# A change to a kernel

A Trainium2 kernel in Tile. Each change is traced through the code before it is run; then its result is given, and at the end why.

## The inputs

From the reference program:

~~~python
D_MODEL = 1024
BATCH = 1
SEQ = 512
DEPTH = 2
N_MIXERS = 3
MEM_LEN = 256
DA_HEADS = 8
DA_HEAD_DIM = 64
DA_QBLOCK = 128
ROPE_THETA = 10000.0
POOL_WINDOWS = (2, 4, 8, 16)
POOL_GROUPS = len(POOL_WINDOWS)
POOL_GROUP_DIM = D_MODEL // POOL_GROUPS
RET_HEADS = 4
RET_QK_DIM = D_MODEL // RET_HEADS
RET_V_DIM = 2 * RET_QK_DIM
RET_CHUNK = 128
XA_HEADS = 4
XA_HEAD_DIM = D_MODEL // XA_HEADS
D_FF = 2816
DEEPNORM_ALPHA = (2 * DEPTH) ** 0.25
DEEPNORM_BETA = (8 * DEPTH) ** -0.25
LN_EPS = 1e-5
N_DA = len(range(0, DEPTH, N_MIXERS))
N_POOL = len(range(1, DEPTH, N_MIXERS))
N_RET = len(range(2, DEPTH, N_MIXERS))
kernel_name = "hybrid_diffattn_pool_retention_deepnorm"
_drawn_inputs = setup_inputs
def setup_inputs(seed: int = 0) -> dict:
    key = jax.random.key(seed)
    ks = jax.random.split(key, 24)
    f32 = jnp.float32
    D, F = D_MODEL, D_FF
    nrm = lambda k, shape, std: jax.random.normal(k, shape, f32) * std
    x = nrm(ks[0], (BATCH, SEQ, D), 1.0)
    mem = nrm(ks[1], (BATCH, MEM_LEN, D), 1.0)
    offset = jax.random.randint(ks[2], (BATCH, 1), 0, 4096, dtype=jnp.int32)
    positions = (jnp.arange(SEQ, dtype=jnp.int32)[None, :] + offset).astype(jnp.int32)
    ffn_w_in = nrm(ks[3], (DEPTH, 2, D, 2 * F), D ** -0.5)
    ffn_w_out = nrm(ks[4], (DEPTH, 2, F, D), F ** -0.5 * DEEPNORM_BETA)
    ln_g = 1.0 + nrm(ks[5], (DEPTH, 4, D), 0.02)
    ln_b = nrm(ks[6], (DEPTH, 4, D), 0.02)
    da_w_qkv = nrm(ks[7], (N_DA, D, 3 * DA_HEADS * 2 * DA_HEAD_DIM), D ** -0.5)
    da_w_o = nrm(ks[8], (N_DA, DA_HEADS * 2 * DA_HEAD_DIM, D),
                 (DA_HEADS * 2 * DA_HEAD_DIM) ** -0.5 * DEEPNORM_BETA)
    da_lam_q = nrm(ks[9], (N_DA, 2, DA_HEAD_DIM), 0.1)
    da_lam_k = nrm(ks[10], (N_DA, 2, DA_HEAD_DIM), 0.1)
    da_subln_g = 1.0 + nrm(ks[11], (N_DA, 2 * DA_HEAD_DIM), 0.02)
    pool_w = nrm(ks[12], (N_POOL, POOL_GROUPS, POOL_GROUP_DIM, POOL_GROUP_DIM),
                 POOL_GROUP_DIM ** -0.5 * DEEPNORM_BETA)
    pool_b = nrm(ks[13], (N_POOL, POOL_GROUPS, POOL_GROUP_DIM), 0.02)
    pool_scale = 1.0 + nrm(ks[14], (N_POOL, D), 0.02)
    ret_w_qkvg = nrm(ks[15], (N_RET, D, 2 * RET_HEADS * RET_QK_DIM + 2 * RET_HEADS * RET_V_DIM),
                     D ** -0.5)
    ret_w_o = nrm(ks[16], (N_RET, RET_HEADS * RET_V_DIM, D),
                  (RET_HEADS * RET_V_DIM) ** -0.5 * DEEPNORM_BETA)
    xa_wq = nrm(ks[17], (DEPTH, D, D), D ** -0.5)
    xa_wkv = nrm(ks[18], (DEPTH, D, 2 * D), D ** -0.5)
    xa_wo = nrm(ks[19], (DEPTH, D, D), D ** -0.5 * DEEPNORM_BETA)
    return {"x": x, "mem": mem, "positions": positions,
            "ffn_w_in": ffn_w_in, "ffn_w_out": ffn_w_out, "ln_g": ln_g, "ln_b": ln_b,
            "da_w_qkv": da_w_qkv, "da_w_o": da_w_o, "da_lam_q": da_lam_q,
            "da_lam_k": da_lam_k, "da_subln_g": da_subln_g,
            "pool_w": pool_w, "pool_b": pool_b, "pool_scale": pool_scale,
            "ret_w_qkvg": ret_w_qkvg, "ret_w_o": ret_w_o,
            "xa_wq": xa_wq, "xa_wkv": xa_wkv, "xa_wo": xa_wo}
def setup_inputs(seed=0):
    import zlib
    import numpy as np
    out = dict(_drawn_inputs(seed))
    spreads = {}
    factors = {'da_lam_q': 8.0, 'da_subln_g': 23.537, 'pool_b': 4.029, 'pool_scale': 25.197}
    for name, (base, spread) in spreads.items():
        noise = np.random.default_rng([zlib.crc32(name.encode()), seed]).standard_normal(out[name].shape)
        drawn = base * np.exp(spread * noise) if base else spread * noise
        out[name] = __import__('jax').numpy.asarray(drawn.astype(out[name].dtype))
    for name, factor in factors.items():
        out[name] = (out[name] * factor).astype(out[name].dtype)
    return out
~~~

## The kernel

This version passes the check below. Parts that the changes do not touch are left out, as marked.

~~~python
# ... lines 1 to 4 stand in the diff
from concourse import mybir
F32 = mybir.dt.float32
F32R = mybir.dt.float32r
I32 = mybir.dt.int32
AF = mybir.ActivationFunctionType
ALU = mybir.AluOpType
AX = mybir.AxisListType
PSUM = bass.MemoryType.PSUM
P = 128
D = 1024
S = 512
NT = S // P
KC = D // P
DFF = 2816
FC = DFF // P
DEPTH = 2
MEM = 256
ALPHA = (2 * DEPTH) ** 0.25
EPS = 1e-5
DA_H = 8
DA_DK = 64
XA_H = 4
WINDOWS = (2, 4, 8, 16)
# ... lines 28 to 34 stand in the diff
    0x3C23D70A, 0x3BF5B9B0, 0x3BB8449C, 0x3B8A2E77, 0x3B4F3E38, 0x3B1B690D, 0x3AE91528, 0x3AAEC98E,
    0x3A83126F, 0x3A44948C, 0x3A136A16, 0x39DD1725, 0x39A5CB60, 0x3978A815, 0x393A7753, 0x390BD472,
)
def _two_pi_pieces():
# ... lines 39 to 48 left out
def shape_constants():
    p = np.arange(P)
    ident = np.eye(P, dtype=np.float32)
    mask = np.where(p[None, :] > p[:, None], np.float32(NEG), np.float32(0.0)).astype(np.float32)
    quarter, half, e = (p // 32) % 2, (p // 16) % 2, p % 16
    inv = np.array(INV_FREQ_BITS, dtype=np.uint32).view(np.float32)
    rope = np.stack([inv[quarter * 16 + e], np.where(half == 0, -1.0, 1.0)], axis=1).astype(np.float32)
    band = np.zeros((P, 4, 2, BAND), np.float32)
    t = np.arange(BAND)
    for g, w in enumerate(WINDOWS):
        for first in (0, 1):
            cnt = np.minimum(t + 1, w) if first else np.full(BAND, w)
            inside = (t[None, :] >= p[:, None]) & (t[None, :] - p[:, None] < w)
# ... lines 62 to 86 stand in the diff
            raw[:, :, :width], w[:, c0 : c0 + width].rearrange("(k p) n -> p k n", p=P)
        )
        return raw
    def hl(self, shape):
        return (
            self.wp.tile(shape, F32R, tag="wh", name="wh"),
            self.wp.tile(shape, F32R, tag="wl", name="wl"),
        )
    def cols(self, raw, j):
        w = self.hl([P, 8, P])
        self.split(w[0], w[1], raw[:, :, j * P : (j + 1) * P])
        return w
    def cols_rope(self, raw, j):
        nc = self.nc
        w = self.hl([P, 8, P])
        for m in range(2):
            o = slice(m * 64, m * 64 + 64)
            i = slice(j * P + m * 64, j * P + m * 64 + 64)
            src = raw[:, :, i].rearrange("p k (h q e) -> p k q h e", h=2, q=2)
            hi = w[0][:, :, o].rearrange("p k (q h e) -> p k q h e", q=2, h=2)
            lo = w[1][:, :, o].rearrange("p k (q h e) -> p k q h e", q=2, h=2)
            nc.scalar.copy(hi, src)
# ... lines 109 to 114 stand in the diff
            n = min(4, kn - k)
            raw = self.rawp.tile([P, 4, S], F32, tag="raw", name="raw")
            r0 = (k0 + k) * P
            self.nc.sync.dma_start(
                raw[:, :n], w[r0 : r0 + n * P, c0 : c0 + S].rearrange("(k p) n -> p k n", p=P)
            )
            for j in range(0, n, 2):
                t = self.hl([P, 2, S])
                self.split(t[0], t[1], raw[:, j : j + 2])
                got += [(t[0][:, i], t[1][:, i]) for i in range(2)]
        return got
    def xs(self, k, t0=0, t1=S):
        h, j = divmod(k, 4)
        return self.xh[h][:, j, t0:t1], self.xl[h][:, j, t0:t1]
# ... lines 129 to 135 stand in the diff
                    start=k == 0,
                    stop=k == KC - 1,
                )
    def load_gb(self, g, b):
        gt = self.gbp.tile([P, D], F32, tag="g", name="g")
        bt = self.gbp.tile([P, D], F32, tag="b", name="b")
        self.nc.sync.dma_start(gt, g[None, :].to_broadcast([P, D]))
        self.nc.sync.dma_start(bt, b[None, :].to_broadcast([P, D]))
        return gt, bt
# ... lines 145 to 158 left out
    def ln_token(self, t):
        nc, X = self.nc, self.X[t]
# ... lines 161 to 164 left out
        ve = self.smallp.tile([P, 1], F32, tag="ve", name="ve")
        nc.gpsimd.tensor_scalar(ve, mv[:, 1:2], EPS * self.ln_scale**2, None, ALU.add)
        nc.gpsimd.tensor_tensor(rstd, ve, self.mhalf[:, 0:1], ALU.pow)
        for half in range(2):
            c = slice(half * S, (half + 1) * S)
# ... lines 170 to 176 stand in the diff
                nc.sync.dma_start(self.out[t * P : (t + 1) * P, c], X[:, c])
            elif self.make_xt:
                self.turn(t, half)
    def new_xt(self):
        self.xh = [self.xtp.tile([P, 4, S], F32R, tag="xh", name="xh") for _ in range(2)]
        self.xl = [self.xtp.tile([P, 4, S], F32R, tag="xl", name="xl") for _ in range(2)]
    def turn(self, t, half, two_pass=None):
        pt = self.aux("pt").rearrange("p (c n) -> p c n", c=4)
# ... lines 185 to 188 left out
    def transpose4(self, pt, blocks):
        for j, b in enumerate(blocks):
            self.nc.tensor.transpose(pt[:, j], b, self.ident)
    def to_tokens(self, parts, w, k0, kn, first, last, scale):
        nc = self.nc
        for half in range(2):
            c = slice(half * S, (half + 1) * S)
            ws = self.rows(w, k0, kn, half * S)
            for t in range(NT):
                o = slice(t * P, (t + 1) * P)
# ... lines 199 to 205 stand in the diff
                )
                if last:
                    self.ln_half(t, half)
                    if half == 1:
                        self.ln_token(t)
    def ffn(self, layer, j, ln):
        nc = self.nc
        w_in, w_out = self.a["ffn_w_in"][layer, j], self.a["ffn_w_out"][layer, j]
        c = 0
        for n, width in enumerate(FFN_PARTS):
            k0, hs = c, []
            for c in range(k0, k0 + width):
                if c % 2 == 0:
                    raw_g = self.raw_cols(w_in, c * P)
                    raw_u = self.raw_cols(w_in, DFF + c * P)
                wg, wu = self.cols(raw_g, c % 2), self.cols(raw_u, c % 2)
# ... lines 222 to 250 stand in the diff
        M = float(1.5 * 2**23)
        def rounded(dst, src, by):
            V.tensor_scalar(dst, src, float(np.float32(by)), M, ALU.mult, ALU.add)
            V.tensor_scalar(dst, dst, M, None, ALU.subtract)
        def less(m, c):
            V.scalar_tensor_tensor(r, m, -c, r, ALU.mult, ALU.add)
# ... lines 257 to 269 left out
        pi = float(np.nextafter(np.float32(math.pi), np.float32(0.0)))
        V.tensor_scalar(r, r, pi, -pi, ALU.min, ALU.max)
        nc.scalar.activation(Sn, r, AF.Sin, scale=self.rope[:, 1:2])
        V.scalar_tensor_tensor(k, r, -1.0, r, ALU.mult, ALU.max)
        V.tensor_scalar(k, k, -1.0, float(np.float32(math.pi / 2)), ALU.mult, ALU.add)
# ... lines 275 to 449 stand in the diff
                        q = pooled[2 * g + k]
                        self.mm3(
                            ps[:, j * 256 : (j + 1) * 256],
                            (q[0][:, o], q[1][:, o]),
                            wg[2 * g + k],
# ... lines 455 to 465 stand in the diff
        raw = self.rawp.tile([P, 2, D], F32, tag="raw", name="mem")
        nc.sync.dma_start(raw, self.a["mem"][0].rearrange("(m p) d -> p m d", p=P))
        self.memT = []
        for c in range(0, KC, 2):
            pt = self.aux("pt").rearrange("p (c m n) -> p c m n", c=2, m=2)
            for i in range(2):
                for m in range(2):
# ... lines 473 to 513 stand in the diff
                o = slice((tt + i) * P, (tt + i + 1) * P)
                for c in range(2):
                    q = qs[c]
# ... lines 517 to 525 stand in the diff
                nc.scalar.activation(
                    p[:, i], sc[:, i], AF.Exp, bias=mx[:, i : i + 1], accum_out=sm[:, i : i + 1]
                )
# ... lines 529 to 577 stand in the diff
            self.tokp = pool("tok", 1)
            self.xtp = pool("xt", 2)
# ... lines 580 to 591 stand in the diff
                nc.sync.dma_start(self.X[t], a["x"][0, t * P : (t + 1) * P, :])
                if t == 0:
                    self.ident = c([P, P], "ident")
                    nc.sync.dma_start(self.ident, a["ident"])
            self.mhalf = c([P, NT], "mhalf")
            nc.gpsimd.memset(self.mhalf, -0.5)
            self.new_xt()
# ... lines 599 to 623 stand in the diff
        self.rope_tables()
        m = self.tmp("mask", (P, P))
        nc.sync.dma_start(m, a["mask"])
# ... lines 627 to 634 stand in the diff
    "da_lam_q", "da_lam_k", "da_subln_g", "pool_w", "pool_b", "pool_scale",
    "xa_wq", "xa_wkv", "xa_wo",
]
def kernel(**inputs):
    import concourse.bacc as _bacc
# ... lines 640 to 655 left out
~~~

## The check

Each version is built for the chip and then run in the instruction-level simulator with its race detector on. The run must end, and the outputs must be finite and agree with the reference within bounds. A version can fail by a data race, a semaphore race, a deadlock, NaN or inf, wrong values, a read of memory that it has not written, or a refusal by the build. The simulator fills memory that was never written with NaN and refuses most reads of bytes that still belong to an earlier tile. Tile gives a tile its slot at its first write; tiles of one tag take their slots in the order in which the code first writes them, while other ready work may be reordered; a deadlock over slots is found when the kernel is built.

## Change 1, to the kernel above

~~~diff
--- before.py
+++ after.py
@@ -1,4 +1,5 @@
 import math
+from contextlib import ExitStack, contextmanager
 import numpy as np
 import concourse.bass as bass
 import concourse.tile as tile
@@ -28,7 +29,7 @@
 LAM_INIT = 0.8 - 0.6 * math.exp(-0.3 * 0)
 NEG = -float(2.0**100)
 BAND = P + 16
-FFN_PARTS = (8, 8, 6)
+FFN_PARTS = (8, 6, 8)
 INV_FREQ_BITS = (
     0x3F800000, 0x3F3FF911, 0x3F0FF59A, 0x3ED7E89B, 0x3EA1E89B, 0x3E72D423, 0x3E361887, 0x3E088D77,
     0x3DCCCCCD, 0x3D99940D, 0x3D6655C2, 0x3D2CBA15, 0x3D0186E3, 0x3CC2434F, 0x3C91AD39, 0x3C5A7BF2,
@@ -62,25 +63,58 @@
             band[:, g, first, :] = inside * (np.float32(1.0) / cnt.astype(np.float32))[None, :]
             band[:, g, first, :P] -= ident
     return {"ident": ident, "mask": mask, "rope": rope, "band": band}
+WAIT = object()
+def drain(units):
+    for _ in units:
+        pass
 class Trunk:
     def __init__(self, tc, a, out, upto=8):
         self.tc, self.nc, self.a, self.out, self.upto = tc, tc.nc, a, out, upto
+        self.side = []
     def split(self, hi, lo, src):
         self.nc.scalar.copy(hi, src)
         self.nc.vector.tensor_sub(lo, src, hi.bitcast(F32))
-    def big(self, name, shape=(P, S), dtype=F32R):
-        return self.bigp.tile(list(shape), dtype, tag="big", name=name)
+    def split_scaled(self, hi, lo, src, scale):
+        self.nc.scalar.activation(hi, src, AF.Copy, scale=scale)
+        self.nc.vector.scalar_tensor_tensor(
+            lo, src, scale, hi.bitcast(F32), ALU.mult, ALU.subtract
+        )
+    def act(self, tag, shape=(P, S), dtype=F32R):
+        return self.phase.tile(list(shape), dtype, tag=tag, name=tag, bufs=self.bufs[tag])
+    def pair(self, tag, shape=(P, S)):
+        return self.act(tag, shape), self.act(tag, shape)
+    @contextmanager
+    def phase_pool(self, **bufs):
+        with self.tc.tile_pool(name="phase", bufs=1, reuse_waits="tile") as p:
+            self.phase, self.bufs = p, bufs
+            yield
     def mm(self, name):
         return self.mmp.tile([P, S], F32, tag="mm", name=name)
     def aux(self, name):
         return self.auxp.tile([P, S], F32, tag="aux", name=name)
-    def tmp(self, name, shape=(P, S)):
-        return self.tmpp.tile(list(shape), F32, tag="tmp", name=name)
+    def small(self, tag, shape=(P, 2)):
+        return self.smallp.tile(list(shape), F32, tag=tag, name=tag)
+    def tmp(self, tag, shape=(P, S)):
+        return self.act(tag, shape, F32)
     def mm3(self, out, w, x, start, stop):
         mm = self.nc.tensor.matmul
         mm(out, w[0], x[0], start=start, stop=False)
         mm(out, w[0], x[1], start=False, stop=False)
         mm(out, w[1], x[0], start=False, stop=stop)
+        return 3 * max(107, out.shape[-1] * 0.42)
+    def weave(self, main, side, gap):
+        self.clock, credit = 0, 0
+        for ns in main:
+            self.clock += ns
+            credit += ns
+            while credit >= gap:
+                credit = 0 if next(side, WAIT) is WAIT else credit - gap
+        self.clock = float("inf")
+        drain(side)
+    def raw(self, shape, src):
+        t = self.rawp.tile([P] + list(shape), F32, tag="raw", name="raw")
+        self.nc.sync.dma_start(t, src)
+        return t
     def raw_cols(self, w, c0, width=256):
         raw = self.rawp.tile([P, 8, 256], F32, tag="raw", name="raw")
         self.nc.sync.dma_start(
@@ -109,6 +143,13 @@
             for q in range(2):
                 nc.vector.tensor_sub(lo[:, :, q], src[:, :, q], hi[:, :, q].bitcast(F32))
         return w
+    def wide(self, raw):
+        got = []
+        for j in range(0, 8, 4):
+            t = self.hl([P, 4, 256])
+            self.split(t[0], t[1], raw[:, j : j + 4])
+            got += [(t[0][:, i], t[1][:, i]) for i in range(4)]
+        return got
     def rows(self, w, k0, kn, c0):
         got = []
         for k in range(0, kn, 4):
@@ -129,7 +170,7 @@
     def project(self, out, w, parts=((0, S),)):
         for t0, t1 in parts:
             for k in range(KC):
-                self.mm3(
+                yield self.mm3(
                     out[:, t0:t1],
                     (w[0][:, k], w[1][:, k]),
                     self.xs(k, t0, t1),
@@ -170,7 +211,7 @@
             nc.vector.scalar_tensor_tensor(
                 X[:, c], X[:, c], mv[:, 0:1], g[:, c], ALU.subtract, ALU.mult
             )
-            nc.vector.scalar_tensor_tensor(
+            (nc.gpsimd if t < NT - 1 else nc.vector).scalar_tensor_tensor(
                 X[:, c], X[:, c], rstd, b[:, c], ALU.mult, ALU.add
             )
             if self.last_ln:
@@ -199,7 +240,7 @@
                 ps = self.mm("ps")
                 for k in range(kn):
                     h = parts[k]
-                    self.mm3(ps, (h[0][:, o], h[1][:, o]), ws[k], k == 0, k == kn - 1)
+                    yield self.mm3(ps, (h[0][:, o], h[1][:, o]), ws[k], k == 0, k == kn - 1)
                 X = self.X[t][:, c]
                 nc.vector.scalar_tensor_tensor(
                     X, X, scale if first else 1.0, ps, ALU.mult, ALU.add
@@ -222,29 +263,29 @@
                 g, u = self.mm("g"), self.mm("u")
                 if c == 0:
                     for p in ((0, 3 * P), (3 * P, S)):
-                        self.project(g, wg, (p,))
-                        self.project(u, wu, (p,))
+                        drain(self.project(g, wg, (p,)))
+                        drain(self.project(u, wu, (p,)))
                 else:
-                    self.project(g, wg)
-                    self.project(u, wu)
+                    drain(self.project(g, wg))
+                    drain(self.project(u, wu))
                 s = self.tmp("silu")
                 nc.scalar.activation(s, g, AF.Silu)
-                h = self.tmp("h")
+                h = self.tmp("gu")
                 nc.vector.tensor_tensor(h, s, u, ALU.mult)
-                hi, lo = self.big("hh"), self.big("hl")
+                hi, lo = self.pair("h")
                 self.split(hi, lo, h)
                 hs.append((hi, lo))
             c += 1
             last = n == len(FFN_PARTS) - 1
             if last:
                 self.begin_ln(layer, ln, 2.0)
-            self.to_tokens(hs, w_out, k0, width, n == 0, last, 2.0 * ALPHA)
+            drain(self.to_tokens(hs, w_out, k0, width, n == 0, last, 2.0 * ALPHA))
     def rope_tables(self):
         nc = self.nc
         C, Sn = self.ropeC, self.ropeS
-        pi32 = self.tmpp.tile([P, S], I32, tag="tmp", name="pos_i")
+        pi32 = self.act("rope", dtype=I32)
         nc.sync.dma_start(pi32, self.a["positions"].to_broadcast([P, S]))
-        ang, k, kh, r = (self.tmp(n) for n in ("ang", "k", "kh", "r"))
+        ang, k, kh, r = (self.tmp("rope") for _ in range(4))
         V = nc.vector
         V.tensor_copy(ang, pi32)
         V.tensor_scalar(ang, ang, self.rope[:, 0:1], None, ALU.mult)
@@ -275,175 +316,213 @@
         nc.scalar.activation(C, k, AF.Sin)
     def lam(self):
         nc = self.nc
-        lq = self.tmp("lq", (P, 2, DA_DK))
-        lk = self.tmp("lk", (P, 2, DA_DK))
+        lq = self.tmp("p", (P, 2, DA_DK))
+        lk = self.tmp("p", (P, 2, DA_DK))
         nc.sync.dma_start(lq, self.a["da_lam_q"][0][None].to_broadcast([P, 2, DA_DK]))
         nc.sync.dma_start(lk, self.a["da_lam_k"][0][None].to_broadcast([P, 2, DA_DK]))
         nc.vector.tensor_tensor(lq, lq, lk, ALU.mult)
-        d = self.constp.tile([P, 2], F32, name="lam_d")
+        d = self.ropep.tile([P, 2], F32, name="lam_d")
         nc.vector.tensor_reduce(d, lq, AX.X, ALU.add)
         nc.scalar.activation(d, d, AF.Exp)
-        n = self.constp.tile([P, 1], F32, name="nlam")
+        n = self.ropep.tile([P, 1], F32, name="nlam")
         nc.vector.tensor_sub(n, d[:, 0:1], d[:, 1:2])
         nc.vector.tensor_scalar(n, n, LAM_INIT, -1.0, ALU.add, ALU.mult)
         return n
-    def da_values(self, half):
-        ws = self.rows(self.a["da_w_qkv"][0], 0, KC, 2 * D + half * S)
+    def da_values(self, h):
+        raw = self.raw_cols(self.a["da_w_qkv"][0], 2 * D + h * P)
+        ws = self.wide(raw)
         vs = []
-        for t in range(NT):
-            ps = self.mm("v")
-            for k in range(KC):
-                self.mm3(ps, self.xs(k, t * P, (t + 1) * P), ws[k], k == 0, k == KC - 1)
-            v = self.big("vh"), self.big("vl")
+        for t in range(0, NT, 2):
+            ps = self.mm("v").rearrange("p (t n) -> p t n", t=2)
+            for i in range(2):
+                o = (t + i) * P
+                for k in range(KC):
+                    yield self.mm3(ps[:, i], self.xs(k, o, o + P), ws[k], k == 0, k == KC - 1)
+            v = self.pair("v", (P, 2, 256))
             self.split(v[0], v[1], ps)
-            vs.append(v)
+            vs += [(v[0][:, i], v[1][:, i]) for i in range(2)]
         return vs
     def da_rope(self, ps, scale):
         nc = self.nc
-        t1, t2 = self.tmp("t1"), self.tmp("t2")
+        t1, t2 = self.tmp("rt"), self.tmp("rt")
         nc.vector.stream_shuffle(t2, ps, [(i + 16) % 32 for i in range(32)])
-        nc.vector.scalar_tensor_tensor(t1, ps, scale, self.ropeC, ALU.mult, ALU.mult)
-        nc.vector.scalar_tensor_tensor(t2, t2, scale, self.ropeS, ALU.mult, ALU.mult)
-        nc.vector.tensor_tensor(t1, t1, t2, ALU.add)
-        r = self.big("rh"), self.big("rl")
-        self.split(r[0], r[1], t1)
+        nc.vector.tensor_tensor(t1, ps, self.ropeC, ALU.mult)
+        nc.gpsimd.tensor_tensor(t2, t2, self.ropeS, ALU.mult)
+        nc.gpsimd.tensor_tensor(t1, t1, t2, ALU.add)
+        r = self.pair("qk")
+        self.split_scaled(r[0], r[1], t1, scale)
         return r
-    def da_head(self, h, q, k, vs, nlam):
-        nc = self.nc
-        po = self.aux("po").rearrange("p (i e) -> p i e", i=NT)
-        hv = slice((h % 4) * P, (h % 4 + 1) * P)
+    def da_scores(self, st, i):
+        nc = self.nc
+        q, k, n = st["q"], st["k"], (i + 1) * P
+        qi, kn = slice(i * P, n), slice(0, n)
+        mx, sm, cf = self.small("mx"), self.small("sm"), self.small("cf", (P, 1))
+        rc = st["rc"][:, i]
+        sc = [self.aux("sc")[:, :n] for m in range(2)]
+        mm = nc.tensor.matmul
+        for m in range(2):
+            r = slice(m * DA_DK, (m + 1) * DA_DK)
+            mm(sc[m], q[0][r, qi], k[0][r, kn], start=True, stop=False)
+            mm(sc[m], q[0][r, qi], k[1][r, kn], start=False, stop=False)
+            mm(sc[m], q[1][r, qi], k[0][r, kn], start=False, stop=False)
+            mm(sc[m][:, n - P :], self.identr, self.maskr, start=False, stop=True)
+        p = [self.tmp("p")[:, :n] for m in range(2)]
+        for m in range(2):
+            nc.vector.tensor_reduce(mx[:, m : m + 1], sc[m], AX.X, ALU.max, negate=True)
+            nc.scalar.activation(
+                p[m], sc[m], AF.Exp, bias=mx[:, m : m + 1], accum_out=sm[:, m : m + 1]
+            )
+        nc.vector.reciprocal(rc, sm)
+        nc.vector.scalar_tensor_tensor(cf, sm[:, 0:1], self.nlam, rc[:, 1:2], ALU.mult, ALU.mult)
+        nc.vector.scalar_tensor_tensor(p[0], p[1], cf, p[0], ALU.mult, ALU.add)
+        st["p", i] = p[0]
+    def da_turn(self, st, i):
+        pt = self.aux("pt").rearrange("p (c n) -> p c n", c=NT)
+        p = st.pop(("p", i))
+        self.transpose4(pt, [p[:, j * P : (j + 1) * P] for j in range(i + 1)])
+        a = self.pair("a", (P, NT, P))
+        self.split(a[0][:, : i + 1], a[1][:, : i + 1], pt[:, : i + 1])
+        st["a", i] = a
+    def da_out(self, st, i):
+        nc = self.nc
+        if i == 0:
+            st["po"] = self.aux("po").rearrange("p (i e) -> p i e", i=NT)
+        hv = slice((st["h"] % 2) * P, (st["h"] % 2 + 1) * P)
+        a, vs, po = st.pop(("a", i)), st["v"], st["po"]
+        for j in range(i + 1):
+            self.mm3(
+                po[:, i],
+                (a[0][:, j], a[1][:, j]),
+                (vs[j][0][:, hv], vs[j][1][:, hv]),
+                j == 0,
+                j == i,
+            )
+        if i < NT - 1:
+            return
+        o = self.tmp("o", (P, NT, P))
+        sq, f = self.small("sq", (P, NT)), self.small("f", (P, NT))
         for i in range(NT):
-            n = (i + 1) * P
-            qi = slice(i * P, (i + 1) * P)
-            mx = self.smallp.tile([P, 2], F32, tag="mx", name="mx")
-            sm = self.smallp.tile([P, 2], F32, tag="sm", name="sm")
-            scs = [self.aux("sc")[:, :n] for m in range(2)]
-            ps = []
-            for m in range(2):
-                r = slice(m * DA_DK, (m + 1) * DA_DK)
-                kn = slice(0, n)
-                mm = nc.tensor.matmul
-                mm(scs[m], q[0][r, qi], k[0][r, kn], start=True, stop=False)
-                mm(scs[m], q[0][r, qi], k[1][r, kn], start=False, stop=False)
-                mm(scs[m], q[1][r, qi], k[0][r, kn], start=False, stop=False)
-                mm(scs[m][:, n - P :], self.identr, self.maskr, start=False, stop=True)
-            for m in range(2):
-                nc.vector.tensor_reduce(mx[:, m : m + 1], scs[m], AX.X, ALU.max, negate=True)
-            for m in range(2):
-                p = self.tmp("p")[:, :n]
-                nc.scalar.activation(p, scs[m], AF.Exp, bias=mx[:, m : m + 1], accum_out=sm[:, m : m + 1])
-                ps.append(p)
-            rc = self.smallp.tile([P, 2], F32, tag="rc", name="rc")
-            nc.vector.reciprocal(rc, sm)
-            nc.vector.tensor_scalar(ps[1], ps[1], rc[:, 1:2], nlam, ALU.mult, ALU.mult)
-            nc.vector.scalar_tensor_tensor(ps[0], ps[0], rc[:, 0:1], ps[1], ALU.mult, ALU.add)
-            pt = self.aux("pt").rearrange("p (c n) -> p c n", c=NT)
-            self.transpose4(pt, [ps[0][:, j * P : (j + 1) * P] for j in range(i + 1)])
-            ah = self.big("ah").rearrange("p (c n) -> p c n", c=NT)
-            al = self.big("al").rearrange("p (c n) -> p c n", c=NT)
-            self.split(ah[:, : i + 1], al[:, : i + 1], pt[:, : i + 1])
-            for j in range(i + 1):
-                self.mm3(
-                    po[:, i],
-                    (ah[:, j], al[:, j]),
-                    (vs[j][0][:, hv], vs[j][1][:, hv]),
-                    j == 0,
-                    j == i,
-                )
-        sq = self.smallp.tile([P, NT], F32, tag="sq", name="sq")
-        junk = self.tmp("junk").rearrange("p (i e) -> p i e", i=NT)
+            nc.scalar.activation(o[:, i], po[:, i], AF.Square, accum_out=sq[:, i : i + 1])
+        G, r0 = nc.gpsimd, st["rc"][:, :, 0]
+        G.tensor_tensor(f, sq, r0, ALU.mult)
+        G.tensor_tensor(f, f, r0, ALU.mult)
+        G.tensor_scalar(f, f, 1.0 / P, EPS, ALU.mult, ALU.add)
+        G.tensor_tensor(f, f, self.mhalf, ALU.pow)
+        G.tensor_tensor(f, f, r0, ALU.mult)
         for i in range(NT):
-            nc.scalar.activation(junk[:, i], po[:, i], AF.Square, accum_out=sq[:, i : i + 1])
-        ms = self.smallp.tile([P, NT], F32, tag="ms", name="ms")
-        rs = self.smallp.tile([P, NT], F32, tag="rs", name="rs")
-        nc.gpsimd.tensor_scalar(ms, sq, 1.0 / P, EPS, ALU.mult, ALU.add)
-        nc.gpsimd.tensor_tensor(rs, ms, self.mhalf, ALU.pow)
-        o = self.big("o", (P, NT, P), F32)
-        for i in range(NT):
-            nc.vector.scalar_tensor_tensor(
-                o[:, i], po[:, i], rs[:, i : i + 1], self.subg, ALU.mult, ALU.mult
-            )
-        return o
+            nc.scalar.activation(o[:, i], po[:, i], AF.Copy, scale=f[:, i : i + 1])
+        st["o"] = o
+    def da_turn_out(self, st):
+        pt, o = self.aux("pt"), st.pop("o")
+        self.transpose4(pt.rearrange("p (c n) -> p c n", c=NT), [o[:, i] for i in range(NT)])
+        hi, lo = self.pair("oT")
+        self.split_scaled(hi, lo, pt, self.subg)
+        return hi, lo
+    def da_main(self):
+        w, w_o = self.a["da_w_qkv"][0], self.a["da_w_o"][0]
+        for h in range(DA_H):
+            if h % 2 == 0:
+                vs = yield from self.da_values(h)
+                rq, rk = self.raw_cols(w, h * P), self.raw_cols(w, D + h * P)
+            q = self.mm("q")
+            yield from self.project(q, self.cols_rope(rq, h % 2))
+            q = self.da_rope(q, DA_DK**-0.5)
+            k = self.mm("k")
+            yield from self.project(k, self.cols_rope(rk, h % 2))
+            k = self.da_rope(k, 1.0)
+            rc = self.small("rc", (P, NT, 2))
+            self.heads.append((self.clock, {"h": h, "q": q, "k": k, "v": vs, "rc": rc}))
+        yield from self.to_tokens(self.oT[:4], w_o, 0, 4, True, False, ALPHA)
+    def da_side(self):
+        n = DA_H * NT
+        for s in range(n + 6):
+            h, i = divmod(s, NT)
+            if s < n:
+                while h >= len(self.heads) or self.clock < self.heads[h][0] + 6000:
+                    yield WAIT
+                self.da_scores(self.heads[h][1], i)
+                yield
+            h, i = divmod(s - 2, NT)
+            if 0 <= s - 2 < n:
+                self.da_turn(self.heads[h][1], i)
+                yield
+            h, i = divmod(s - 3, NT)
+            if 0 <= s - 3 < n:
+                self.da_out(self.heads[h][1], i)
+                yield
+            h, i = divmod(s - 5, NT)
+            if 0 <= s - 5 < n and i == NT - 1:
+                self.oT[h] = self.da_turn_out(self.heads[h][1])
+                yield
     def diff_attention(self, layer, ln):
-        w = self.a["da_w_qkv"][0]
-        nlam = self.lam()
-        os = []
-        for h in range(DA_H):
-            if h % 4 == 0:
-                vs = self.da_values(h // 4)
-            if h % 2 == 0:
-                rq, rk = self.raw_cols(w, h * P), self.raw_cols(w, D + h * P)
-            q, k = self.mm("q"), self.mm("k")
-            self.project(q, self.cols_rope(rq, h % 2))
-            self.project(k, self.cols_rope(rk, h % 2))
-            q, k = self.da_rope(q, DA_DK**-0.5), self.da_rope(k, 1.0)
-            os.append(self.da_head(h, q, k, vs, nlam))
-        parts = []
-        for h in range(DA_H):
-            pt = self.aux("pt").rearrange("p (c n) -> p c n", c=NT)
-            self.transpose4(pt, [os[h][:, i] for i in range(NT)])
-            o = self.big("oh"), self.big("ol")
-            self.split(o[0], o[1], pt.rearrange("p c n -> p (c n)"))
-            parts.append(o)
+        self.nlam = self.lam()
+        self.heads, self.oT = [], [None] * DA_H
+        self.weave(self.da_main(), self.da_side(), 1000)
+        self.load_memory()
         self.begin_ln(layer, ln, 1.0)
-        self.to_tokens(parts, self.a["da_w_o"][0], 0, KC, True, True, ALPHA)
+        drain(self.to_tokens(self.oT[4:], self.a["da_w_o"][0], 4, 4, False, True, ALPHA))
     def pool_mixer(self, layer, ln):
-        nc = self.nc
-        sc, bs = self.load_gb(
-            self.a["pool_scale"][0], self.a["pool_b"][0].rearrange("g c -> (g c)")
+        nc, L = self.nc, self.layerp
+        w = self.a["pool_w"][0].rearrange("g k n -> (g k) n")
+        sc, bs = (L.tile([P, D], F32, name=n) for n in ("pool_scale", "pool_bias"))
+        nc.sync.dma_start(sc, self.a["pool_scale"].to_broadcast([P, D]))
+        nc.sync.dma_start(
+            bs, self.a["pool_b"].rearrange("l g c -> l (g c)").to_broadcast([P, D])
         )
-        bandh, bandl = self.big("bandh", (P, 4, P)), self.big("bandl", (P, 4, 16))
-        bandf = self.big("bandf", (P, 4, P))
-        spill = self.big("spill", (P, 4, 16))
-        braw = self.rawp.tile([P, 4, 2, BAND], F32, tag="raw", name="braw")
-        nc.sync.dma_start(braw, self.a["band"])
-        nc.scalar.copy(bandh, braw[:, :, 0, :P])
-        nc.scalar.copy(spill, braw[:, :, 0, P:])
-        nc.scalar.copy(bandf, braw[:, :, 1, :P])
+        bandh, bandf = (L.tile([P, 4, BAND], F32R, name=n) for n in ("bandh", "bandf"))
+        bandl = L.tile([P, 4, 16], F32R, name="bandl")
+        braw = self.raw([4, 2, BAND], self.a["band"])
+        nc.scalar.copy(bandh, braw[:, :, 0])
+        nc.scalar.copy(bandf, braw[:, :, 1])
         nc.vector.tensor_sub(bandl, braw[:, :, 1, :16], bandf[:, :, :16].bitcast(F32))
-        wraw = self.rawp.tile([P, 8, 256], F32, tag="raw", name="wraw")
-        nc.sync.dma_start(wraw, self.a["pool_w"][0].rearrange("g (k p) n -> p (g k) n", p=P))
+        nc.gpsimd.tensor_tensor(bs, bs, sc, ALU.mult)
         wg = []
+        raw = self.raw([KC, 256], w.rearrange("(k p) n -> p k n", p=P))
+        for g in range(4):
+            r = raw[:, 2 * g : 2 * g + 2]
+            f = sc[:, None, g * 256 : (g + 1) * 256].to_broadcast([P, 2, 256])
+            nc.vector.tensor_tensor(r, r, f, ALU.mult)
         for j in range(2):
             t = self.hl([P, 4, 256])
-            self.split(t[0], t[1], wraw[:, 4 * j : 4 * j + 4])
+            self.split(t[0], t[1], raw[:, 4 * j : 4 * j + 4])
             wg += [(t[0][:, i], t[1][:, i]) for i in range(4)]
-        xs = []
+        self.new_xt()
+        xs = [[], []]
         for t in range(NT):
-            xs.append([])
             for half in range(2):
-                x = self.big("xth"), self.big("xtl")
+                j = 2 * (t % 2) + half
+                x = self.xh[t // 2][:, j], self.xl[t // 2][:, j]
                 self.split(x[0], x[1], self.X[t][:, half * S : (half + 1) * S])
-                xs[t].append(x)
+                xs[half].append(x)
+            nc.gpsimd.scalar_tensor_tensor(self.X[t], self.X[t], ALPHA, bs, ALU.mult, ALU.add)
+        zero = L.tile([P, P], F32R, name="zero")
+        nc.vector.tensor_scalar(zero, bandh[:, 0].bitcast(F32), 0.0, None, ALU.mult)
         pooled = []
         mm = nc.tensor.matmul
+        yield
         for c in range(KC):
             g = c // 2
             half, o = c // 4, slice((c % 4) * P, (c % 4 + 1) * P)
             pp = self.aux("pp")
+            mm(pp, zero, self.xh[half][:, 0], start=True, stop=False)
             for t in range(NT):
-                xh, xl = (x[:, o] for x in xs[t][half])
-                out = pp[:, t * P : (t + 1) * P]
-                m = bandf[:, g] if t == 0 else bandh[:, g]
-                mm(out, xh, m, start=True, stop=False)
+                xh, xl = (x[:, o] for x in xs[half][t])
+                n = BAND if t < NT - 1 else P
+                out = pp[:, t * P : t * P + n]
+                m = (bandf if t == 0 else bandh)[:, g, :n]
+                mm(out, xh, m, start=False, stop=False)
                 if t == 0:
                     mm(out[:, :16], xh, bandl[:, g], start=False, stop=False)
-                else:
-                    yh, yl = (x[:, o] for x in xs[t - 1][half])
-                    mm(out[:, :16], yh, spill[:, g], start=False, stop=False)
-                    mm(out[:, :16], yl, spill[:, g], start=False, stop=False)
-                mm(out, xl, m, start=False, stop=True)
-            q = self.big("ph"), self.big("pl")
+                mm(out, xl, m, start=False, stop=t == NT - 1)
+            q = self.pair("pooled")
             self.split(q[0], q[1], pp)
             pooled.append(q)
-        nc.vector.tensor_tensor(bs, bs, sc, ALU.mult)
-        for t in range(NT):
-            nc.vector.scalar_tensor_tensor(self.X[t], self.X[t], ALPHA, bs, ALU.mult, ALU.add)
+            yield
         self.begin_ln(layer, ln, 1.0)
         for t in range(NT):
             o = slice(t * P, (t + 1) * P)
             for half in range(2):
-                ps = self.mm("ps")
+                ps = self.aux("ps")
                 for j in range(2):
                     g = half * 2 + j
                     for k in range(2):
@@ -455,11 +534,10 @@
                             k == 0,
                             k == 1,
                         )
-                c = slice(half * S, (half + 1) * S)
-                y = self.tmp("y")
-                nc.vector.tensor_tensor(y, ps, sc[:, c], ALU.mult)
-                nc.vector.tensor_tensor(self.X[t][:, c], self.X[t][:, c], y, ALU.add)
+                X = self.X[t][:, half * S : (half + 1) * S]
+                nc.vector.tensor_tensor(X, X, ps, ALU.add)
                 self.ln_half(t, half)
+                yield
             self.ln_token(t)
     def load_memory(self):
         nc = self.nc
@@ -473,41 +551,38 @@
                     self.nc.tensor.transpose(
                         pt[:, i, m], raw[:, m, (c + i) * P : (c + i + 1) * P], self.ident
                     )
-            t = self.memp.tile([P, 2, MEM], F32R, name=f"memh{c}"), self.memp.tile(
-                [P, 2, MEM], F32R, name=f"meml{c}"
-            )
+            t = tuple(self.memp.tile([P, 2, MEM], F32R, name=f"mem{c}{n}") for n in "hl")
             self.split(t[0], t[1], pt.rearrange("p c m n -> p c (m n)"))
             self.memT += [(t[0][:, i], t[1][:, i]) for i in range(2)]
     def xa_kv(self, w, h):
         nc = self.nc
         rk = self.raw_cols(w, h * 256)
-        ps = self.aux("pk").rearrange("p (c n) -> p c n", c=2)
+        ps = self.mm("pk").rearrange("p (c n) -> p c n", c=2)
         for j in range(2):
             wk = self.cols(rk, j)
             for k in range(KC):
-                self.mm3(ps[:, j], (wk[0][:, k], wk[1][:, k]), self.memT[k], k == 0, k == KC - 1)
-        kt = self.big("kth", (P, 2, MEM)), self.big("ktl", (P, 2, MEM))
+                yield self.mm3(
+                    ps[:, j], (wk[0][:, k], wk[1][:, k]), self.memT[k], k == 0, k == KC - 1
+                )
+        kv = lambda: tuple(
+            self.kvp.tile([P, 2, MEM], F32R, tag="kv", name="kv", bufs=8) for _ in range(2)
+        )
+        kt = kv()
         self.split(kt[0], kt[1], ps)
-        rv = self.raw_cols(w, D + h * 256)
-        wv = []
-        for j in range(2):
-            t = self.hl([P, 4, 256])
-            self.split(t[0], t[1], rv[:, 4 * j : 4 * j + 4])
-            wv += [(t[0][:, i], t[1][:, i]) for i in range(4)]
-        ps = self.aux("pv").rearrange("p (m n) -> p m n", m=2)
+        wv = self.wide(self.raw_cols(w, D + h * 256))
+        ps = self.mm("pv").rearrange("p (m n) -> p m n", m=2)
         for m in range(2):
             o = slice(m * P, (m + 1) * P)
             for k in range(KC):
                 mt = self.memT[k]
-                self.mm3(ps[:, m], (mt[0][:, o], mt[1][:, o]), wv[k], k == 0, k == KC - 1)
-        v = self.big("xvh", (P, 2, MEM)), self.big("xvl", (P, 2, MEM))
+                yield self.mm3(ps[:, m], (mt[0][:, o], mt[1][:, o]), wv[k], k == 0, k == KC - 1)
+        v = kv()
         self.split(v[0], v[1], ps)
         return kt, v
-    def xa_head(self, h, qs, kt, v):
-        nc = self.nc
-        pTs = [self.aux("pT") for _ in range(0)]
-        ph = [self.big("pTh") for _ in range(2)]
-        pl = [self.big("pTl") for _ in range(2)]
+    def xa_head(self, qs, kt, v):
+        nc = self.nc
+        pT = [self.pair("pT") for _ in range(2)]
+        ps = []
         for tt in range(0, NT, 2):
             sc = self.aux("xs").rearrange("p (t n) -> p t n", t=2)
             for i in range(2):
@@ -517,9 +592,7 @@
                     self.mm3(
                         sc[:, i], (q[0][:, o], q[1][:, o]), (kt[0][:, c], kt[1][:, c]), c == 0, c == 1
                     )
-            mx = self.smallp.tile([P, 2], F32, tag="mx", name="mx")
-            sm = self.smallp.tile([P, 2], F32, tag="sm", name="sm")
-            rc = self.smallp.tile([P, 2], F32, tag="rc", name="rc")
+            mx, sm, rc = self.small("mx"), self.small("sm"), self.small("rx")
             nc.vector.tensor_reduce(mx, sc, AX.X, ALU.max, negate=True)
             p = self.tmp("p", (P, 2, MEM))
             for i in range(2):
@@ -529,49 +602,72 @@
             nc.vector.reciprocal(rc, sm)
             for i in range(2):
                 nc.vector.tensor_scalar(p[:, i], p[:, i], rc[:, i : i + 1], None, ALU.mult)
+            ps.append(p)
+            yield
+        for tt in range(0, NT, 2):
+            p = ps[tt // 2]
             pt = self.aux("pt").rearrange("p (m i n) -> p m i n", m=2, i=2)
             for m in range(2):
                 for i in range(2):
                     nc.tensor.transpose(pt[:, m, i], p[:, i, m * P : (m + 1) * P], self.ident)
             for m in range(2):
                 o = slice(tt * P, (tt + 2) * P)
-                self.split(ph[m][:, o], pl[m][:, o], pt[:, m].rearrange("p i n -> p (i n)"))
-        outs = []
+                self.split(pT[m][0][:, o], pT[m][1][:, o], pt[:, m].rearrange("p i n -> p (i n)"))
+            yield
         for c in range(2):
             e = slice(c * P, (c + 1) * P)
             po = self.aux("xo")
             for m in range(2):
-                self.mm3(po, (v[0][:, m, e], v[1][:, m, e]), (ph[m], pl[m]), m == 0, m == 1)
-            o = self.big("xoh"), self.big("xol")
+                self.mm3(po, (v[0][:, m, e], v[1][:, m, e]), pT[m], m == 0, m == 1)
+            o = self.pair("oT")
             self.split(o[0], o[1], po)
-            outs.append(o)
-        return outs
-    def cross_attention(self, layer, ln):
-        nc = self.nc
+            self.oT.append(o)
+            yield
+    def early_kv(self, layer, heads):
+        for h in range(heads):
+            self.kv.append((yield from self.xa_kv(self.a["xa_wkv"][layer], h)))
+    def xa_main(self, layer):
         wq, wkv = self.a["xa_wq"][layer], self.a["xa_wkv"][layer]
-        parts = []
-        if layer == 0:
-            self.load_memory()
+        early = len(self.kv)
         for h in range(XA_H):
-            kt, v = self.xa_kv(wkv, h)
+            if h >= len(self.kv):
+                self.kv.append((yield from self.xa_kv(wkv, h)))
+            kt, v = self.kv[h]
             raw = self.raw_cols(wq, h * 256)
             qs = []
             for c in range(2):
                 ps = self.mm("xq")
-                self.project(ps, self.cols(raw, c))
-                q = self.big("xqh"), self.big("xql")
-                sc = (D // XA_H) ** -0.5
-                nc.scalar.activation(q[0], ps, AF.Copy, scale=sc)
-                nc.vector.scalar_tensor_tensor(
-                    q[1], ps, sc, q[0].bitcast(F32), ALU.mult, ALU.subtract
-                )
+                yield from self.project(ps, self.cols(raw, c))
+                q = self.pair("q")
+                self.split_scaled(q[0], q[1], ps, (D // XA_H) ** -0.5)
                 qs.append(q)
-            parts += self.xa_head(h, qs, kt, v)
+            self.heads.append((self.clock, (qs, kt, v)))
+            if 0 < early and h + early < XA_H:
+                self.kv.append((yield from self.xa_kv(wkv, h + early)))
+        yield from self.to_tokens(self.oT, self.a["xa_wo"][layer], 0, 4, True, False, ALPHA)
+    def xa_side(self):
+        for h in range(XA_H):
+            while h >= len(self.heads) or self.clock < self.heads[h][0] + 3000:
+                yield WAIT
+            yield from self.xa_head(*self.heads[h][1])
+    def cross_attention(self, layer, ln):
+        bufs = dict(q=8, p=4, pT=6, oT=10)
+        if layer == 0:
+            self.kv = []
+            with self.phase_pool(kv=8, **bufs):
+                self.kvp = self.phase
+                self.xa(layer, ln)
+        else:
+            with self.phase_pool(**bufs):
+                self.xa(layer, ln)
+            self.close_side()
+    def xa(self, layer, ln):
+        self.heads, self.oT = [], []
+        self.weave(self.xa_main(layer), self.xa_side(), 3000)
         self.begin_ln(layer, ln, 1.0)
-        self.to_tokens(parts, self.a["xa_wo"][layer], 0, KC, True, True, ALPHA)
+        drain(self.to_tokens(self.oT[4:], self.a["xa_wo"][layer], 4, 4, False, True, ALPHA))
     def run(self):
         tc, nc, a = self.tc, self.nc, self.a
-        from contextlib import ExitStack
         with ExitStack() as ctx:
             pool = lambda name, bufs, **k: ctx.enter_context(tc.tile_pool(name=name, bufs=bufs, **k))
             self.constp = pool("const", 1)
@@ -580,12 +676,10 @@
             self.rawp = pool("raw", 2)
             self.wp = pool("w", 5)
             self.gbp = pool("gb", 1)
-            self.tmpp = pool("tmp", 5)
             self.smallp = pool("small", 4)
             self.memp = pool("mem", 1)
-            self.bigp = pool("big", 30)
-            self.mmp = pool("mm", 4, space=PSUM)
-            self.auxp = pool("aux", 4, space=PSUM)
+            self.mmp = pool("mm", 2, space=PSUM)
+            self.auxp = pool("aux", 6, space=PSUM)
             c = lambda shape, name, dt=F32: self.constp.tile(shape, dt, name=name)
             self.X = [self.tokp.tile([P, D], F32, name=f"X{t}") for t in range(NT)]
             for t in range(NT):
@@ -599,25 +693,47 @@
             for t in range(NT):
                 for half in range(2):
                     self.turn(t, half)
-            done = 0
-            for layer in range(DEPTH):
-                for ln in range(4):
-                    if ln == 0:
-                        self.ffn(layer, 0, ln)
-                        if layer == 0:
-                            self.da_constants()
-                    elif ln == 1:
-                        (self.diff_attention, self.pool_mixer)[layer](layer, ln)
-                    elif ln == 2:
-                        self.cross_attention(layer, ln)
-                    else:
-                        self.ffn(layer, 1, ln)
-                    done += 1
-                    if done == self.upto:
-                        return
+            stages = (self.ffn_first, self.mixer, self.cross_attention, self.ffn_second)
+            for i in range(self.upto):
+                layer, ln = divmod(i, 4)
+                stages[ln](layer, ln)
+            while self.side:
+                self.close_side()
+    def side_pool(self, name):
+        self.side.append(self.tc.tile_pool(name=name, bufs=1, side="right"))
+        return self.side[-1].__enter__()
+    def close_side(self):
+        self.side.pop().__exit__(None, None, None)
+    def ffn_first(self, layer, ln):
+        bufs = dict(h=20, silu=2, gu=2)
+        if layer == 0:
+            self.ropep = self.side_pool("rope")
+            with self.phase_pool(**bufs, rope=5, mask=1):
+                self.ffn(layer, 0, ln)
+                self.da_constants()
+        else:
+            self.kvp = self.side_pool("kv")
+            self.layerp = self.side_pool("pool")
+            with self.phase_pool(h=18, silu=2, gu=2):
+                self.ffn(layer, 0, ln)
+    def ffn_second(self, layer, ln):
+        with self.phase_pool(h=20, silu=2, gu=2):
+            self.ffn(layer, 1, ln)
+    def mixer(self, layer, ln):
+        if layer == 0:
+            with self.phase_pool(v=8, qk=6, rt=2, p=4, a=4, o=1, oT=10):
+                self.diff_attention(layer, ln)
+            self.close_side()
+        else:
+            with self.phase_pool(pooled=16):
+                side = self.pool_mixer(layer, ln)
+                next(side)
+                self.kv = []
+                self.weave(self.early_kv(layer, 2), side, 1200)
+            self.close_side()
     def da_constants(self):
         nc, a = self.nc, self.a
-        c = lambda shape, name, dt=F32: self.constp.tile(shape, dt, name=name)
+        c = lambda shape, name, dt=F32: self.ropep.tile(shape, dt, name=name)
         self.rope = c([P, 2], "rope")
         nc.sync.dma_start(self.rope, a["rope"])
         self.ropeC, self.ropeS = c([P, S], "ropeC"), c([P, S], "ropeS")
@@ -627,8 +743,8 @@
         self.maskr, self.identr = c([P, P], "maskr", F32R), c([P, P], "identr", F32R)
         nc.vector.tensor_copy(self.maskr, m)
         nc.vector.tensor_copy(self.identr, self.ident)
-        self.subg = c([P, P], "subg")
-        nc.sync.dma_start(self.subg, a["da_subln_g"].to_broadcast([P, P]))
+        self.subg = c([P, 1], "subg")
+        nc.sync.dma_start(self.subg, a["da_subln_g"].rearrange("a p -> p a"))
         nc.vector.tensor_scalar(self.subg, self.subg, 1.0 - LAM_INIT, None, ALU.mult)
 _INS = [
     "x", "mem", "positions", "ffn_w_in", "ffn_w_out", "ln_g", "ln_b", "da_w_qkv", "da_w_o",
~~~

### Trace

1. The hunks in order.
 - FFN_PARTS becomes (8, 6, 8).
 - `big`/`tmpp` give way to per-phase pools with counts per tag. `split_scaled`, `weave`, `raw` and `wide` are new.
 - `project` and `to_tokens` become generators. `ln_token` moves one operation to gpsimd for t < 3.
 - `ffn` uses tags silu, gu and h; `rope_tables` uses tag rope (5).
 - Attention normalises after the value product and runs as main and side generators.
 - `pool_mixer` uses `layerp` tiles, 144-column bands and a zero matmul per bank.
 - `xa_kv` goes to mm banks and tag kv; `xa_head` is staged.
 - PSUM is mm 2, aux 6. Side pools rope, kv and pool are opened on the right. `subg` becomes [P, 1].

2. FFN parts. Widths 8, 6, 8 sum to 22 = FC. The starts are c = 0, 8, 14, all even, so `if c % 2 == 0` loads raw before each odd chunk. Part 1 has `rows` with kn = 6, giving n = 4 then 2. At most 8 + 6 = 14 chunks, or 28 h tiles, could be wanted over two parts against 20 slots (18 in layer 1's `ffn_first`), but part 0's tiles are released by its own `to_tokens`, which is traced before part 1's later writes. Closed.

3. Are all generators consumed? In `ffn` each `project` and `to_tokens` is wrapped in `drain`. `da_main` and `xa_main` use `yield from`. `diff_attention` and `xa` drain the second half. In `weave`, `next(side, WAIT)` returns None for work and WAIT otherwise. After main ends, `self.clock = float("inf")` opens the waits and `drain(side)` finishes. Closed.

4. Attention algebra. The old row is p0·r0 + p1·r1·nlam. The new code has cf = sm0·nlam·r1 and p0 + cf·p1, which is the old row divided by r0. Then f = sq·r0·r0/P + EPS, to the power −0.5, times r0, and po·f is the old normalised value. `rc` is [P, NT, 2] and its column i is written by `nc.vector.reciprocal(rc, sm)` in each `da_scores`, before `st["rc"][:, :, 0]` is read at i = 3. Values agree.

5. `subg`. The transposed output has feature e on partitions. `rearrange("a p -> p a")` gives [128, 1], so one gain per partition is the right orientation. It is written in `da_constants`, before the first `da_turn_out`. The scale is a pointer scalar on both ScalarE and VectorE, and both may read PSUM. Closed.

6. GpSimd operands. `t2`, `t1`, `ropeS`, `sq`, `f`, `rc`, `mhalf`, X, `rstd` and b are all SBUF. `nc.vector.tensor_tensor(t1, ps, self.ropeC, ...)` takes PSUM on VectorE. The Trainium skill's PSUM page bars GpSimd from PSUM, and none of the new GpSimd lines names a PSUM tile. Closed.

7. Banks: mm 2 + aux 6 = 8 tiles of 2 KiB, which fills the eight banks. `pt`, `po` and two `sc` live together need 4 aux. Closed.

8. Can oT deadlock? DA writes 16 oT tiles against 10 slots. Heads 0..4 take 10. Head 5's pair waits for `to_tokens(self.oT[:4], ...)`, which is traced after head 7's projection. Those matmuls need X, mm banks and w slots, none of them held by head 5's split. Its `pt` holds one aux bank of six. Heads 5 to 7 need 6 slots and the first four heads give back 8. No cycle is seen on the printed lines, though other ready work has to pass the waiting split.

9. Space, the fullest phase, in bytes per partition.
 - Fixed: X 16384, xh/xl 32768, raw 16384, w 5·2·4096 = 40960, gb 8192, mem 8·2048 = 16384, together 131072.
 - DA phase: v 16384, qk 12288, rt 4096, p 8192, a 8192, o 2048, oT 20480 = 71680.
 - Rope side: 4096 + 1024 plus a few small tiles, about 5300.
 - Ident 512; small tiles about 2000.
 - The sum is near 210600, against about 208 KiB. It fits, with about 2 KiB spare. The left-out lines may hold further small tiles, so this stays a slight risk.
 - Layer 1 ffn: h 36864 + silu and gu 8192, kv side 16384, pool side 8192 + 2·2304 + 256 + 512 = 13568; that is 75008 over the fixed part, also below the limit.

10. Pool bands. `band` is (P, 4, 2, BAND) with `BAND = P + 16` = 144. `bandh` and `bandf` are now `L.tile([P, 4, BAND], F32R, name=n)`, where the old `bandh` was (P, 4, P). `nc.scalar.copy(bandh, braw[:, :, 0])` copies [128, 4, 144] into the same shape. `bandl` takes `[:, :, :16]` on both sides. These match.

11. Pool matmuls. For t = 0 the output is columns 0..143, for t = 1 128..271, for t = 2 256..399, and for t = 3, with n = 128, 384..511. Columns 128..143 get both the spill of tile 0 and the band of tile 1. `mm(pp, zero, self.xh[half][:, 0], start=True, stop=False)` covers all 512 columns first, so each later write adds onto a set bit, by the Trainium skill's PSUM accumulation rules. The spill columns of `bandf` divide by w because t + 1 > 16. The arithmetic is sound, provided `zero` holds zeros.

12. Who writes `zero`? `zero = L.tile([P, P], F32R, name="zero")` is [128, 128]. The writer is `nc.vector.tensor_scalar(zero, bandh[:, 0].bitcast(F32), 0.0, None, ALU.mult)`. Does the input match? `bandh[:, 0]` drops the group axis of [128, 4, 144] and leaves [128, 144]; the bitcast F32R to F32 keeps 4-byte elements, so 144 remain. The output names 128 elements per partition and the input 144. No slice `:P` stands on the line. The matmul lines do slice, through `[:, g, :n]`; this line does not. An elementwise VectorE operation has one output per input element, and the Trainium skill's write-accounting section states that a program writing more or fewer elements than the destination pattern promises hangs. The operand pair is therefore illegal.

13. When is it met? `pool_mixer` runs up to its first bare `yield` at `next(side)` in `mixer` for layer 1, while the instructions are still being traced. A shape check there would come before scheduling, so before any slot deadlock or race could be found.

14. Remaining places. Folding `pool_scale` into the weights and into `bs` gives X·ALPHA + b·s + pooled·(w·s), as before. `early_kv` fills heads 0 and 1; `xa_main` adds 2 and 3 when `h + early < XA_H`. The kv side pool has 8 tiles, 4 per head, so head 2 waits for the release of head 0, whose reader is traced in the side. Side pools close in stack order: pool after the mixer, kv after cross attention. No second fault found.

15. Weighing. The 144-against-128 operand pair is certain on every schedule and is met while the kernel is traced. The tight DA space total and the oT wait are only possible faults. The forecast is that the build refuses the `tensor_scalar` into `zero` for mismatched shapes; the remaining doubt is whether the builder tolerates a longer input.

Verdict before the run: the build refuses it (chance of passing: 8 in 100).

### Result

The version was refused by the build.

~~~text
ValueError: I-2341: Engine Pool is invalid for TensorScalarPtr instruction. Must be DVE. A scalar_tensor_tensor runs only on the Vector engine (DVE), and the compiler refuses the program. Use nc.vector.scalar_tensor_tensor
  line 282, in ffn: drain(self.to_tokens(hs, w_out, k0, width, n == 0, last, 2.0 * ALPHA))
  line 68, in drain: for _ in units:
  line 251, in to_tokens: self.ln_token(t)
  line 214, in ln_token: (nc.gpsimd if t < NT - 1 else nc.vector).scalar_tensor_tensor(
~~~

## Trying a fix

The message says that a `scalar_tensor_tensor` was issued on Engine Pool and must be on DVE. Its lines run from 282 in `ffn` through `drain` and `to_tokens` to line 214 in `ln_token`. There change 1 wrote `(nc.gpsimd if t < NT - 1 else nc.vector)`, and NT is 4, so t = 0, 1 and 2 select gpsimd. The first FFN with `last` true reaches this while the code is traced, before any pool mixing. Step 6 checked only where the GpSimd operands lie, not whether the engine has the instruction. The repair has to issue the operation on VectorE, which does the multiply by `rstd` and add of `b` in one instruction as before; splitting it for GpSimd would add instructions. `pool_mixer` has the same slip on `self.X[t]` with `ALPHA` and `bs`, mended alike. The 144-against-128 input for `zero`, found in step 12, is sliced to `:P`.

~~~diff
--- before.py
+++ after.py
@@ -212,5 +212,5 @@
                 X[:, c], X[:, c], mv[:, 0:1], g[:, c], ALU.subtract, ALU.mult
             )
-            (nc.gpsimd if t < NT - 1 else nc.vector).scalar_tensor_tensor(
+            nc.vector.scalar_tensor_tensor(
                 X[:, c], X[:, c], rstd, b[:, c], ALU.mult, ALU.add
             )
@@ -495,7 +495,7 @@
                 self.split(x[0], x[1], self.X[t][:, half * S : (half + 1) * S])
                 xs[half].append(x)
-            nc.gpsimd.scalar_tensor_tensor(self.X[t], self.X[t], ALPHA, bs, ALU.mult, ALU.add)
+            nc.vector.scalar_tensor_tensor(self.X[t], self.X[t], ALPHA, bs, ALU.mult, ALU.add)
         zero = L.tile([P, P], F32R, name="zero")
-        nc.vector.tensor_scalar(zero, bandh[:, 0].bitcast(F32), 0.0, None, ALU.mult)
+        nc.vector.tensor_scalar(zero, bandh[:, 0, :P].bitcast(F32), 0.0, None, ALU.mult)
         pooled = []
         mm = nc.tensor.matmul
~~~

Every printed `scalar_tensor_tensor` is now on VectorE, and the remaining GpSimd arithmetic uses `tensor_scalar` with immediates or `tensor_tensor`. The input of `zero` has 128 elements, like its output. The patch adds no tile and changes no space total. The first message stopped tracing early, so the attention phase with about 2 KiB spare, the oT and kv slot waits, and the broadcast of `sc[:, None, ...]` are untested. Those keep the doubt moderate. Chance of passing: 72 in 100.

The patched version passed the check.

The run confirms the patched version as a whole; it was not run on a chip. The patch cures the fault for the check and takes back two of the operations that change 1 gave to GpSimd: the multiply-add with `rstd` and `b` in `ln_token`, and the `ALPHA` update in `pool_mixer`. The other GpSimd operations of `ln_token` stay. The sentence above that the repair has to issue the operation on VectorE is too strict, since the message bars only this instruction from Pool. The place in `pool_mixer` could likely keep GpSimd with a `tensor_scalar` by `ALPHA` and a `tensor_tensor` with `bs`, which was not run. The hunks in `pool_mixer` and the `:P` slice were not tested alone.

## Why change 1 failed

The rule that decides the case comes from the message itself: an instruction must be one that the issuing engine may run, and `scalar_tensor_tensor` runs only on the Vector engine. Before the change, `ln_token` issued this operation through `nc.vector`, and the printed gpsimd arithmetic there was only `tensor_scalar` with immediates and `tensor_tensor`, which the build accepts.

On a chip. The build refuses this version, so no program exists and nothing reaches a chip.

The trace in hindsight. The forecast was right about the refusal, but by a wrong cause: steps 12, 13 and 15 rest it on the `zero` operand pair.

Step 6 checked the gpsimd lines for PSUM operands only and never asked whether Pool may run the instruction. Step 14's "No second fault found" is false, since two gpsimd `scalar_tensor_tensor` lines stand in the version. Step 15's "the build refuses the `tensor_scalar` into `zero`" is false: the build stopped in layer 0's `ffn`, before `pool_mixer` was traced.

The count of 144 against 128 is right, and the patched version slices it away. How the build treats that pair was not run, so the "illegal" of step 12 and the "certain" of step 15 are not borne out. The patched version keeps the phase-pool and oT counts, which settles the space and deadlock doubts of steps 8 and 9 for the check.

To carry over. When a change moves an instruction from `nc.vector` to `nc.gpsimd`, check that Pool may run that very instruction, as well as where its operands lie: the build refuses `scalar_tensor_tensor` there, while `tensor_tensor` on SBUF operands passed.
